# A change to a kernel

A Trainium2 kernel in raw Bass. Each change is traced through the code before it is run; then its result is given, and at the end why.

## The inputs

From the reference program:

~~~python
D_MODEL = 1024
BATCH = 1
SEQ = 1024
DEPTH = 1
N_MIXERS = 2
N_META = 16
CHUNK = 64
FRONT_PAD = CHUNK - N_META
MLSTM_HEADS = 4
MLSTM_DQK = 128
MLSTM_DV = 256
GLA_HEADS = 4
GLA_DK = 128
GLA_DV = 256
GLA_GATE_RANK = 16
GLA_TAU = 16.0
N_GROUPS = 4
EXPERTS_PER_GROUP = 8
N_EXPERTS = N_GROUPS * EXPERTS_PER_GROUP
TOP_K = 2
D_EXPERT = 512
MOE_BLOCK = 128
DEEPNORM_ALPHA = (2.0 * DEPTH) ** 0.25
DEEPNORM_BETA = (8.0 * DEPTH) ** -0.25
LN_EPS = 1e-5
NEG = -1e30
kernel_name = "hybrid_mlstm_gla_hier_moe_deepnorm"
~~~

The reference program's inputs, by name, type and shape:

~~~text
x: float32 [1, 1024, 1024]
meta_tokens: float32 [16, 1024]
l0_w_in: float32 [1024, 3080]
l0_b_gates: float32 [8]
l0_head_norm_w: float32 [1024]
l0_w_out: float32 [1024, 1024]
l0_ln1_g: float32 [1024]
l0_ln1_b: float32 [1024]
l0_w_group: float32 [1024, 4]
l0_b_group: float32 [4]
l0_w_router: float32 [1024, 32]
l0_b_router: float32 [32]
l0_w_gate: float32 [32, 1024, 512]
l0_w_up: float32 [32, 1024, 512]
l0_w_down: float32 [32, 512, 1024]
l0_ln2_g: float32 [1024]
l0_ln2_b: float32 [1024]
l1_w_in: float32 [1024, 3088]
l1_w_gate_up: float32 [16, 512]
l1_b_gate: float32 [512]
l1_head_norm_w: float32 [1024]
l1_w_out: float32 [1024, 1024]
l1_ln1_g: float32 [1024]
l1_ln1_b: float32 [1024]
l1_w_group: float32 [1024, 4]
l1_b_group: float32 [4]
l1_w_router: float32 [1024, 32]
l1_b_router: float32 [32]
l1_w_gate: float32 [32, 1024, 512]
l1_w_up: float32 [32, 1024, 512]
l1_w_down: float32 [32, 512, 1024]
l1_ln2_g: float32 [1024]
l1_ln2_b: float32 [1024]
~~~

## The kernel

This version passes the check below. Parts that the changes do not touch are left out, as marked.

~~~python
import concourse.bass as bass
from concourse import mybir
F32 = mybir.dt.float32
F32R = mybir.dt.float32r
BF16 = mybir.dt.bfloat16
I32 = mybir.dt.int32
U32 = mybir.dt.uint32
ALU = mybir.AluOpType
ACT = mybir.ActivationFunctionType
AX = mybir.AxisListType.X
P = 128
D = 1024
KC = D // P
NMETA = 16
T = 1040
L = 116
NT = 9
TP = L * NT
H = 4
DQ = 128
DV = 256
QSCALE = DQ ** -0.5
ALPHA = 2.0 ** 0.25
EPS = 1e-5
NEG = -1e30
GROUPS = 4
PER_GROUP = 8
NE = 32
FE = 512
FC = FE // P
PIECE = 4096
EXTRA = 16
ITEMS = NE + EXTRA
OUT_ROWS = T - NMETA
NF = OUT_ROWS // P
def wait(eng, sem, value):
    if isinstance(value, int) and value <= 0:
        return
    eng.wait_ge(sem, value)
def rows_of(eng, c):
    if isinstance(c, int):
        return slice(c * L, c * L + L)
    return bass.ds(eng.snap(c * L), L)
def build(nc, hcat, w_in, b_gates, head_norm_w, w_out, ln1_g, ln1_b, w_group, b_group, w_router,
          b_router, w_gate, w_up, w_down, ln2_g, ln2_b, out):
    dma_ok = nc.allow_non_contiguous_dma(reason="small parameter vectors and gate columns")
    dma_ok.__enter__()
    proj = nc.dram_tensor("proj", (TP, 3072), F32).ap()
    h1_dram = nc.dram_tensor("h1_rows", (TP, D), F32).ap()
    ys = nc.dram_tensor("expert_rows", (2 * T, D), F32).ap()
    wts_dram = nc.dram_tensor("pair_weights", (TP, 2), F32).ap()
    base = (nc.sbuf_base + 63) // 64 * 64
    cursor = [base]
    def at(name, shape, dt=F32):
        n = 1
        for s in shape[1:]:
            n *= s
        t = nc.alloc_sbuf_tensor_at(name, list(shape), dt, offset=cursor[0])
        cursor[0] += (n * (2 if dt == BF16 else 4) + 31) // 32 * 32
        assert cursor[0] <= nc.sbuf_usable_end, (name, cursor[0])
        return t
    stream_base = cursor[0]
    raw = [at(f"raw{s}", [P, PIECE]) for s in range(3)]
# ... lines 64 to 66 left out
    ident = at("ident", [P, P])
# ... lines 68 to 95 left out
    lg = at("lg", [P, NT, GROUPS + NE])
# ... lines 97 to 120 left out
    ew = at("ew", [P, H * L])
    sw = at("sw", [P, H * L])
    num = at("num", [P, H, DV + 1])
    cst = at("cst", [P, H, DV + 1])
    gt = at("gt", [P, H, DV])
    gated = at("gated", [P, H, DV])
    ohi = at("ohi", [P, KC, L], F32R)
    olo = at("olo", [P, KC, L], F32R)
    z1 = at("z1", [P, D])
    h1t = at("h1t", [P, D])
    h1T = at("h1T", [P, KC, L])
    g1 = at("g1", [P, D])
    b1 = at("b1", [P, D])
    wgr = at("wgr", [P, KC, GROUPS + NE])
    bgr = at("bgr", [P, GROUPS + NE])
    bst = at("bst", [P, H, 6])
    bmv = at("bmv", [P, H, 2])
    ep = at("ep", [P, 8, H])
    lst = at("lst", [P, 2, 6])
    lmv = at("lmv", [P, 4])
    cursor[0] = region
    route_base = cursor[0]
# ... lines 143 to 151 left out
    yt = [at(f"yt{i}", [P, D]) for i in range(2)]
    tix = [at(f"tix{i}", [P, 1], I32) for i in range(2)]
    dix = [at(f"dix{i}", [P, 1], I32) for i in range(2)]
    cursor[0] = route_base
    KN = 2 * NT
# ... lines 157 to 190 left out
    fmv = at("fmv", [P, 4])
    assert cursor[0] <= stream_end
    ps = [nc.alloc_psum_tensor(f"bank{i}", [P, 512], F32) for i in range(8)]
    S = {}
    def sem(name):
        if name not in S:
            S[name] = nc.alloc_semaphore(name)
        return S[name]
# ... lines 199 to 213 left out
    N = {n: sem(n) for n in names}
    def piece_src(g):
        w, c = (w_in, (4, 0, 1, 2, 3, 5)[g]) if g < 6 else (w_out, g - 6)
        return w[:, c * 512:(c + 1) * 512].rearrange("(p k) n -> p k n", k=KC)
    def landed_count(g):
        return 16 * (g // 3 + (g % 3 > 0))
# ... lines 220 to 223 left out
    def rows_load(eng, dst, src, s):
        eng.dma_start(dst[0:112], src[0:112]).then_inc(s, 16)
        eng.dma_start(dst[112:L], src[112:L]).then_inc(s, 16)
# ... lines 227 to 229 left out
    def _(sp):
        def load_piece(g):
            wait(sp, N["lo_done"], 2 * (g - 2))
            sp.dma_start(raw[g % 3][:].rearrange("p (k n) -> p k n", k=KC), piece_src(g)).then_inc(raw_landed[g % 3], 16)
        def load_expert(j, e, k):
            g_slot = (G0 + k) % 3
            wait(sp, N["lo_done"], j * 6 + 2 * (G0 + k - 2))
            src = (gate_w, up_w, down_w)[k]
            sp.dma_start(raw[g_slot][:], src[e, :, :] if isinstance(e, int) else src[bass.ds(e, 1), :, :].rearrange("e p n -> p (e n)")).then_inc(raw_landed[g_slot], 16)
        def load_x(n):
            wait(sp, N["xT_mm"], 2 * (n - 1))
            sp.dma_start(xt[n % 2][0:112, :], hcat[n * L:n * L + 112, :]).then_inc(xt_landed[n % 2], 16)
            sp.dma_start(xt[n % 2][112:L, :], hcat[n * L + 112:(n + 1) * L, :]).then_inc(xt_landed[n % 2], 16)
# ... lines 243 to 260 left out
        sp.wait_ge(N["gate_exp"], 1)
        sp.dma_start(g1[:], vec(ln1_g, P)).then_inc(N["params"], 16)
        sp.dma_start(b1[:], vec(ln1_b, P)).then_inc(N["params"], 16)
        sp.dma_start(wgr[:, :, 0:GROUPS], w_group.rearrange("(p k) n -> p k n", k=KC)).then_inc(N["params"], 16)
        sp.dma_start(wgr[:, :, GROUPS:], w_router.rearrange("(p k) n -> p k n", k=KC)).then_inc(N["params"], 16)
        sp.dma_start(bgr[:, 0:GROUPS], vec(b_group, P)).then_inc(N["params"], 16)
        sp.dma_start(bgr[:, GROUPS:], vec(b_router, P)).then_inc(N["params"], 16)
        def load_residual(c):
            rows = rows_of(sp, c)
            wait(sp, N["z_done"], c * 2)
            rows_load(sp, hres[0:L, :], hcat[rows, :], N["h_in"])
# ... lines 272 to 313 left out
    def _(pool):
# ... lines 315 to 333 left out
        def store(u, s, col):
            wait(pool, N["bank_free"], u + 4)
            n = s[1]
            pool.dma_start(proj[n * L:(n + 1) * L, col], stage[s[0]][0:L, :]).then_inc(N["stored"], 16)
            wait(pool, N["stored"], u * 16 + 16)
            pool.sem_inc(N["stage_free"], 1)
        for n in range(NT):
            store(n, (n % 3, n), slice(4 * 512, 5 * 512))
        with pool.Fori(0, 2) as i:
            for pos in range(2 * NT):
                store(i * 18 + (NT + pos), (pos % 3, pos % NT), bass.ds(pool.snap(i * 1024 + 512 * (pos // NT)), 512))
# ... lines 345 to 347 left out
        g.memset(vext[:, :, DV:DV + 1], 1.0).then_inc(N["ones_ready"], 1)
        def front(c):
            wait(pool, N["qk_in"], c * 32 + 32)
            wait(pool, N["t_mm"], c * 3)
            wait(pool, N["u_mm"], c * 4)
            cc = bass.ds(c, 1) if not isinstance(c, int) else slice(c, c + 1)
            wint = gexp[0:L, 0, cc, :].rearrange("p n h -> p (n h)").unsqueeze(2).to_broadcast([L, H, DQ])
            wsc = gexp[0:L, 2, cc, :].rearrange("p n h -> p (n h)").unsqueeze(2).to_broadcast([L, H, DQ])
            g.tensor_tensor(qs[0:L], qk[0:L, 0], wint, ALU.mult).then_inc(N["qs_done"], 1)
            g.tensor_tensor(ks[0:L], qk[0:L, 1], wsc, ALU.mult).then_inc(N["qs_done"], 1)
        def back(c):
            rows = rows_of(pool, c)
            wait(pool, N["ln_done"], c + 1)
            wait(pool, N["h1_stored"], c * 16)
            wait(pool, N["ht_mm"], c * 2)
            g.tensor_tensor(h1t[0:L, :], z1[0:L, :], g1[0:L, :], ALU.mult)
            pool.drain()
            g.tensor_tensor(h1t[0:L, :], h1t[0:L, :], b1[0:L, :], ALU.add).then_inc(N["h1_done"], 1)
            wait(pool, N["h1_done"], c + 1)
            pool.dma_start(h1_dram[rows, :], h1t[0:L, :]).then_inc(N["h1_stored"], 16)
        pool.wait_ge(N["params"], 16 * 9)
        front(0)
        front(1)
        front(2)
        back(0)
        with pool.Fori(2, NT - 1) as i:
            front(i + 1)
            back(i - 1)
        back(NT - 2)
        back(NT - 1)
        pool.wait_ge(N["lg_done"], NT)
        pool.wait_ge(N["h1_stored"], 16 * NT)
        g.iota(r_iota[:].bitcast(I32), [[1, P]], base=0, channel_multiplier=0)
        g.iota(r_thr[:].bitcast(I32), [[P, 8]], base=P, channel_multiplier=0)
        g.iota(r_kn[0:L, 0, :].rearrange("p (k n) -> p k n", k=2).bitcast(I32), [[1, 2], [2 * L, NT]], base=1, channel_multiplier=2)
        pool.drain()
        g.tensor_copy(r_iota[:], r_iota[:].bitcast(I32))
        g.tensor_copy(r_thr[:], r_thr[:].bitcast(I32))
        g.tensor_copy(r_kn[0:L, 1, :], r_kn[0:L, 0, :].bitcast(I32))
        g.memset(r_kn[0:L, 2, :], 1.0)
        pool.drain()
# ... lines 389 to 398 left out
        def gather(j, b):
            jj = slice(j, j + 1) if isinstance(j, int) else bass.ds(j, 1)
            wait(pool, gathered[b], (j - b) * 8)
            g.tensor_copy(tix[b][:], tokrow[:, jj])
            pool.drain()
            wait(pool, N["xgT_mm"], (j - 1) * 2 if not isinstance(j, int) or j > 1 else 0)
            pool.sem_inc(N["pool_passed"], 1)
            g.indirect_dma_start(xg[b][:], None, h1_dram[0:T, :], bass.IndirectOffsetOnAxis(tix[b][:].bitcast(U32), 0),
                                 bounds_check=last_token, oob_is_err=False).then_inc(gathered[b], 16)
        def scatter(j, b):
            jj = slice(j, j + 1) if isinstance(j, int) else bass.ds(j, 1)
            wait(pool, scattered[b], (j - b) * 8)
            g.tensor_copy(dix[b][:], dstrow[:, jj])
            pool.drain()
            wait(pool, N["y_cp"], j * 2 + 2)
            pool.sem_inc(N["pool_passed"], 1)
            g.indirect_dma_start(ys[0:2 * T, :], bass.IndirectOffsetOnAxis(dix[b][:].bitcast(U32), 0), yt[b][:], None,
                                 bounds_check=last_row, oob_is_err=False).then_inc(scattered[b], 16)
# ... lines 417 to 443 left out
    def _(act):
# ... lines 445 to 462 left out
        def x_hi(n):
            for q in (2 * n, 2 * n + 1):
                half = q % 2
                act.wait_ge(N["xT_mm"], q + 1)
                a.activation(xhi[:, 4 * half:4 * half + 4, n * L:(n + 1) * L], ps[4 + q % 4][:, 0:4 * L].rearrange("p (k t) -> p k t", k=4), ACT.Copy).then_inc(N["x_hi"], 1)
        def evac(u, s, func):
            wait(act, N["blk_mm"], u + 1)
            wait(act, N["stage_free"], u + 1)
            a.activation(stage[s][0:L, :], ps[s][0:L, :], func).then_inc(N["bank_free"], 1)
# ... lines 472 to 474 left out
        act.wait_ge(N["params"], 48)
        a.activation(wg_hi[:], wg_raw[:], ACT.Copy).then_inc(N["gate_l"], 1)
        for n in range(NT):
            if n + 2 < NT:
# ... lines 479 to 482 left out
        act.wait_ge(N["gate_l"], 2)
        a.activation(gtmp[0:L], glf[0:L], ACT.Exp, scale=-1.0).then_inc(N["gate_l"], 1)
        act.wait_ge(N["gate_l"], 4)
        a.activation(gtmp[0:L], gtmp[0:L], ACT.Ln).then_inc(N["gate_l"], 1)
# ... lines 487 to 497 left out
        hi(7)
        def front(c):
            L3 = lambda t: t[:, 0:H * L]
            wait(act, N["t_mm"], c * 3 + 1)
            wait(act, N["s_mm"], c)
            a.activation(L3(qT), ps[4][:, 0:H * L], ACT.Copy, scale=QSCALE).then_inc(N["t_cp"], 1)
            wait(act, N["t_mm"], c * 3 + 2)
            a.activation(L3(kT), ps[5][:, 0:H * L], ACT.Copy).then_inc(N["t_cp"], 1)
            wait(act, N["t_mm"], c * 3 + 3)
            wait(act, N["n_mm"], c * 4)
            a.activation(L3(qsT), ps[6][:, 0:H * L], ACT.Copy).then_inc(N["t_cp"], 1)
            wait(act, N["e_mm"], c + 1)
            wait(act, N["sw_done"], c)
            for h in range(H):
                bias = ga[0:L, c, h:h + 1] if isinstance(c, int) else ga[0:L, bass.ds(c, 1), h:h + 1].rearrange("p n h -> p (n h)")
                last = a.activation(ew[0:L, h * L:(h + 1) * L], ps[7][0:L, h * L:(h + 1) * L], ACT.Exp, bias=bias)
            last.then_inc(N["ew_done"], 1)
        def copy_num(c):
            wait(act, N["gt_done"], c)
            for h in range(H):
                wait(act, N["n_mm"], c * 4 + (h + 1))
                a.activation(num[0:L, h, :], ps[5 + h % 2][0:L, 0:DV + 1], ACT.Copy).then_inc(N["num_done"], 1)
        def tail(c):
            for q in range(2):
                wait(act, N["ht_mm"], c * 2 + (q + 1))
                wait(act, N["lg_mm"], c)
                a.activation(h1T[:, 4 * q:4 * q + 4, :], ps[2 + q][:, 0:4 * L].rearrange("p (k t) -> p k t", k=4), ACT.Copy).then_inc(N["ht_cp"], 1)
        def back_split(c):
            for q in range(2):
                wait(act, N["ot_mm"], c * 2 + (q + 1))
                wait(act, N["y_mm"], c * 2)
                a.activation(ohi[:, 4 * q:4 * q + 4, :], ps[q][:, 0:4 * L].rearrange("p (k t) -> p k t", k=4), ACT.Copy).then_inc(N["o_hi"], 1)
        def scale(c):
            wait(act, N["gt_done"], c + 1)
            wait(act, N["ot_mm"], c * 2)
            for h in range(H):
                last = a.activation(gated[0:L, h, :], gt[0:L, h, :], ACT.Copy, scale=ep[0:L, 5, h:h + 1])
            last.then_inc(N["gated_done"], 1)
        front(0)
        copy_num(0)
        scale(0)
        front(1)
        back_split(0)
        copy_num(1)
        scale(1)
        with act.Fori(2, NT) as i:
            front(i)
            back_split(i - 1)
            tail(i - 2)
            copy_num(i)
            scale(i)
        back_split(NT - 1)
        tail(NT - 2)
        tail(NT - 1)
        def hi_expert(j, k):
            slot = (G0 + k) % 3
            wait(act, raw_landed[slot], j * 16 + landed_count(G0 + k))
            used, per = ((N["g_mm"], 1), (N["u2_mm"], 1), (N["y2_mm"], 2))[k]
            wait(act, used, j * per)
            for part in range(2):
                c = slice(part * 2048, (part + 1) * 2048)
                a.activation(whi[k][:, c], raw[slot][:, c], ACT.Copy).then_inc(N["hi_done"], 1)
        def xg_hi(j, b):
            for q in range(2):
                wait(act, N["xgT_mm"], j * 2 + (q + 1))
                if q == 0:
                    wait(act, N["u2_mm"], j - 1)
                a.activation(xghi[b][:, 4 * q:4 * q + 4, :].rearrange("p k t -> p (k t)"), ps[q][:], ACT.Copy).then_inc(N["xg_hi"], 1)
        def mid(j):
            wait(act, N["g_mm"], j + 1)
            wait(act, N["gu_done"], j)
            a.activation(sg[:], ps[2][:], ACT.Silu).then_inc(N["silu_done"], 1)
            wait(act, N["guT_mm"], j + 1)
            wait(act, N["y2_mm"], j * 2)
            a.activation(ghi[:].rearrange("p k t -> p (k t)"), ps[4][:], ACT.Copy).then_inc(N["g_hi"], 1)
        def y_out(j, b):
            wait(act, scattered[b], (j - b) * 8)
            for q in range(2):
                wait(act, N["y2_mm"], j * 2 + (q + 1))
                a.activation(yt[b][:, q * 512:(q + 1) * 512], ps[5 + q][:], ACT.Copy).then_inc(N["y_cp"], 1)
        act.wait_ge(N["y_mm"], 2 * NT)
        hi_expert(0, 0)
# ... lines 580 to 587 left out
        def item(j, b, last=False):
            if not last:
                hi_expert(j + 1, 0)
                xg_hi(j + 1, 1 - b)
            mid(j)
            if not last:
                hi_expert(j + 1, 1)
            y_out(j, b)
            if not last:
                hi_expert(j + 1, 2)
# ... lines 598 to 604 left out
        for n in range(NF):
            b = n % 2
            act.wait_ge(y_landed[b], 32 * (n // 2 + 1))
            wait(act, N["f_out_done"], n - 1)
            a.activation(zz[b][:], hh[b][:], ACT.Copy, scale=ALPHA).then_inc(N["y0_done"], 1)
    @block.vector
    def _(dve):
        v = nc.vector
        tt, ts, stt = v.tensor_tensor, v.tensor_scalar, v.scalar_tensor_tensor
        def rsqrt(y, x, tmp):
            ts(x, x, EPS, None, ALU.add)
            dve.drain()
            ts(y.bitcast(I32), x.bitcast(I32), 1, None, ALU.logical_shift_right)
            dve.drain()
            ts(y.bitcast(I32), y.bitcast(I32), -1.0, float(0x5F3759DF), ALU.mult, ALU.add)
            dve.drain()
            for _ in range(3):
                tt(tmp, y, y, ALU.mult)
                dve.drain()
                stt(tmp, tmp, -0.5, x, ALU.mult, ALU.mult)
                dve.drain()
                stt(y, tmp, 1.5, y, ALU.add, ALU.mult)
                dve.drain()
        def lo(g):
            for part in range(2):
                wait(dve, N["hi_done"], 2 * g + part + 1)
                if g < 6:
                    c = slice(part * 2048, (part + 1) * 2048)
                    last = tt(wlo[g % 2][:, c], raw[g % 3][:, c], whi[g % 2][:, c].bitcast(F32), ALU.subtract)
                else:
                    for k in range(4 * part, 4 * part + 4):
                        c = slice(k * 512, (k + 1) * 512)
                        last = stt(wlo[g % 2][:, c], raw[g % 3][:, c], hnw[:, k:k + 1], whi[g % 2][:, c].bitcast(F32), ALU.mult, ALU.subtract)
                last.then_inc(N["lo_done"], 1)
        def x_lo(n):
            for q in (2 * n, 2 * n + 1):
                half = q % 2
                dve.wait_ge(N["x_hi"], q + 1)
                cols = (slice(None), slice(4 * half, 4 * half + 4), slice(n * L, (n + 1) * L))
                tt(xlo[cols], ps[4 + q % 4][:, 0:4 * L].rearrange("p (k t) -> p k t", k=4), xhi[cols].bitcast(F32), ALU.subtract).then_inc(N["x_lo"], 1)
        x_lo(0)
        lo(0)
        x_lo(1)
        dve.wait_ge(N["gate_l"], 1)
        tt(wg_lo[:], wg_raw[:], wg_hi[:].bitcast(F32), ALU.subtract).then_inc(N["gate_mm"], 1)
        for n in range(2, NT):
            x_lo(n)
# ... lines 652 to 655 left out
        dve.drain()
        stt(glf[0:L], gts[0:L, :, H:2 * H], -1.0, gts[0:L, :, H:2 * H], ALU.mult, ALU.max).then_inc(N["gate_l"], 1)
        dve.wait_ge(N["gate_l"], 3)
        ts(gtmp[0:L], gtmp[0:L], 1.0, None, ALU.add).then_inc(N["gate_l"], 1)
        dve.wait_ge(N["gate_l"], 5)
        stt(glf[0:L], gts[0:L, :, H:2 * H], 0.0, gtmp[0:L], ALU.min, ALU.subtract).then_inc(N["a_rows"], 1)
        for g in range(2, 6):
            lo(g)
        dve.wait_ge(N["b_mm"], 1)
        v.tensor_copy(gb[0:L].rearrange("p n h -> p (n h)"), ps[6][0:L, 0:NT * H])
        dve.drain()
        tt(ga[0:L], gts[0:L, :, 0:H], gb[0:L], ALU.subtract).then_inc(N["a_rows"], 1)
        dve.wait_ge(N["aT_mm"], 1)
        v.tensor_copy(at_[:, 0:4, :].rearrange("p n t -> p (n t)"), ps[6][0:H, 0:4 * L])
# ... lines 670 to 688 left out
        mlast = gmc[:, :, NT:2 * NT].rearrange("p h n -> p n h")
        tt(garg[0:L, 0], mprev[0:L], gcm[0:L], ALU.subtract)
        stt(garg[0:L, 1], gb[0:L], -1.0, gcm[0:L], ALU.mult, ALU.subtract)
        tt(garg[0:L, 2], ga[0:L], mlast[0:L], ALU.subtract)
        tt(warg[:], mprev, mlast, ALU.subtract).then_inc(N["m_rows"], 1)
        dve.wait_ge(N["m_rows"], 3)
        ts(gexp[0:L, 0], gexp[0:L, 0], QSCALE, None, ALU.mult).then_inc(N["gate_exp"], 1)
        lo(7)
        v.memset(cst[:], 0.0).then_inc(N["c_done"], 1)
        def front(c):
            wait(dve, N["s_mm"], c + 1)
            wait(dve, N["ew_done"], c + 1)
            wait(dve, N["n_mm"], c * 4)
            tt(sw[0:L, :], ps[4][0:L, 0:H * L], ew[0:L, :], ALU.mult).then_inc(N["sw_done"], 1)
        def state(c):
            cc = slice(c, c + 1) if isinstance(c, int) else bass.ds(c, 1)
            dve.drain()
            for h in range(H):
                wait(dve, N["u_mm"], c * 4 + (h + 1))
                stt(cst[:, h, :], cst[:, h, :], wprev[:, cc, h:h + 1].rearrange("p n h -> p (n h)"), ps[(7, 0)[h % 2]][:, 0:DV + 1], ALU.mult, ALU.add).then_inc(N["c_done"], 1)
        def tail(c):
            wait(dve, N["lg_mm"], c + 1)
            cc = slice(c, c + 1) if isinstance(c, int) else bass.ds(c, 1)
            tt(lg[0:L, cc, :].rearrange("p n g -> p (n g)"), ps[5][0:L, 0:GROUPS + NE], bgr[0:L, :], ALU.add).then_inc(N["lg_done"], 1)
        def back_split(c):
            for q in range(2):
                wait(dve, N["o_hi"], c * 2 + (q + 1))
                s = slice(4 * q, 4 * q + 4)
                tt(olo[:, s, :], ps[q][:, 0:4 * L].rearrange("p (k t) -> p k t", k=4), ohi[:, s, :].bitcast(F32), ALU.subtract).then_inc(N["o_lo"], 1)
        def head_norm(c):
            cc = slice(c, c + 1) if isinstance(c, int) else bass.ds(c, 1)
            wait(dve, N["num_done"], c * 4 + 4)
            for h in range(H):
                v.bn_stats(bst[0:L, h, :], num[0:L, h, 0:DV])
            den = num[0:L, :, DV:DV + 1].rearrange("p h o -> p (h o)")
            stt(ep[0:L, 0, :], den, -1.0, den, ALU.mult, ALU.max)
            dve.drain()
            for h in range(H):
                v.bn_aggr(bmv[0:L, h, :], bst[0:L, h, :])
            tt(ep[0:L, 1, :], ep[0:L, 0, :], gexp[0:L, 1, cc, :].rearrange("p n h -> p (n h)"), ALU.max)
            dve.drain()
            v.reciprocal(ep[0:L, 2, :], ep[0:L, 1, :])
            dve.drain()
            tt(ep[0:L, 3, :], ep[0:L, 2, :], ep[0:L, 2, :], ALU.mult)
            dve.drain()
            tt(ep[0:L, 4, :], ep[0:L, 3, :], bmv[0:L, :, 1:2].rearrange("p h o -> p (h o)"), ALU.mult)
            dve.drain()
            rsqrt(ep[0:L, 6, :], ep[0:L, 4, :], ep[0:L, 7, :])
            wait(dve, N["gated_done"], c)
            tt(ep[0:L, 5, :], ep[0:L, 6, :], ep[0:L, 2, :], ALU.mult)
            wait(dve, N["o_in"], c * 32 + 32)
            for h in range(H):
                last = stt(gt[0:L, h, :], num[0:L, h, 0:DV], bmv[0:L, h, 0:1], osig[0:L, h, :], ALU.subtract, ALU.mult)
            last.then_inc(N["gt_done"], 1)
        def residual(c, q):
            s = slice(q * 512, (q + 1) * 512)
            if q == 0:
                wait(dve, N["h_in"], c * 32 + 32)
                wait(dve, N["h1_done"], c)
            wait(dve, N["y_mm"], c * 2 + (q + 1))
            stt(z1[0:L, s], hres[0:L, s], ALPHA, ps[2 + q][0:L, :], ALU.mult, ALU.add).then_inc(N["z_done"], 1)
        def norm(c):
            dve.drain()
            for q in range(2):
                v.bn_stats(lst[0:L, q, :], z1[0:L, q * 512:(q + 1) * 512])
            dve.drain()
            v.bn_aggr(lmv[0:L, 0:2], lst[0:L, :, :].rearrange("p a b -> p (a b)"))
            dve.drain()
            rsqrt(lmv[0:L, 2:3], lmv[0:L, 1:2], lmv[0:L, 3:4])
            ts(z1[0:L, :], z1[0:L, :], lmv[0:L, 0:1], lmv[0:L, 2:3], ALU.subtract, ALU.mult).then_inc(N["ln_done"], 1)
        front(0)
        state(0)
        head_norm(0)
        dve.wait_ge(N["params"], 16 * 9)
        front(1)
        back_split(0)
        residual(0, 0)
        state(1)
        head_norm(1)
        residual(0, 1)
        norm(0)
        with dve.Fori(2, NT) as i:
            front(i)
            back_split(i - 1)
            tail(i - 2)
            residual(i - 1, 0)
            state(i)
            head_norm(i)
            residual(i - 1, 1)
            norm(i - 1)
        back_split(NT - 1)
        tail(NT - 2)
        residual(NT - 1, 0)
        residual(NT - 1, 1)
        norm(NT - 1)
        tail(NT - 1)
        def lo_expert(j, k):
            slot = (G0 + k) % 3
            for part in range(2):
                c = slice(part * 2048, (part + 1) * 2048)
                wait(dve, N["hi_done"], j * 6 + (2 * (G0 + k) + part + 1))
                tt(wlo[k][:, c], raw[slot][:, c], whi[k][:, c].bitcast(F32), ALU.subtract).then_inc(N["lo_done"], 1)
        lo_expert(0, 0)
        lo_expert(0, 1)
        dve.wait_ge(N["r_arg"], 1)
        dve.wait_ge(N["lg_done"], NT)
        def over_last(ap, k):
            return ap.unsqueeze(2).to_broadcast([ap.shape[0], ap.shape[1], k])
        def over_mid(ap, k):
            return ap.unsqueeze(1).to_broadcast([ap.shape[0], k, ap.shape[1]])
        def red(out, in_, op):
            v.tensor_reduce(out, in_, AX, op)
        i4 = over_mid(r_iota[0:L, 0:GROUPS], NT)
        i8 = over_mid(r_iota[0:L, 0:PER_GROUP], NT)
        gl = lg[0:L, :, 0:GROUPS]
        sc = lambda k: r_s[0:L, k, :]
        red(sc(0), gl, ALU.max)
        dve.drain()
        tt(r_eq4[0:L], gl, over_last(sc(0), GROUPS), ALU.is_lt)
        tt(r_g4[0:L], gl, over_last(sc(0), GROUPS), ALU.subtract)
        dve.drain()
        stt(r_eq4[0:L], r_eq4[0:L], 64.0, i4, ALU.mult, ALU.add)
# ... lines 811 to 822 left out
        for k in range(2):
# ... lines 824 to 833 left out
            if k == 0:
                stt(r_in[0:L], r_oh8[0:L, 0], -3e38, r_in[0:L], ALU.mult, ALU.add)
                dve.drain()
        tt(sc(5), sc(3), sc(2), ALU.subtract).then_inc(N["r_arg"], 1)
        oh5 = r_oh[0:L].rearrange("p (k n) (g e) -> p k n g e", k=2, g=GROUPS)
        for k in range(2):
# ... lines 840 to 916 left out
        dve.drain()
        ts(tokrow[:], dstrow[:], 1, None, ALU.arith_shift_right).then_inc(N["routed"], 1)
        def xg_lo(j, b):
            for q in range(2):
                wait(dve, N["xg_hi"], j * 2 + (q + 1))
                s = slice(4 * q, 4 * q + 4)
                tt(xglo[b][:, s, :].rearrange("p k t -> p (k t)"), ps[q][:], xghi[b][:, s, :].rearrange("p k t -> p (k t)").bitcast(F32), ALU.subtract).then_inc(N["xg_lo"], 1)
        def times_up(j):
            wait(dve, N["silu_done"], j + 1)
            wait(dve, N["u2_mm"], j + 1)
            tt(gu[:], sg[:], ps[3][:], ALU.mult).then_inc(N["gu_done"], 1)
        def hidden_lo(j):
            wait(dve, N["g_hi"], j + 1)
            tt(glo[:].rearrange("p k t -> p (k t)"), ps[4][:], ghi[:].rearrange("p k t -> p (k t)").bitcast(F32), ALU.subtract).then_inc(N["g_lo"], 1)
        lo_expert(0, 2)
        xg_lo(0, 0)
        pairs_m1 = dve.value_load(npm1[0:1, 0:1], min_val=NE // 2 - 1, max_val=ITEMS // 2 - 1)
        def item(j, b, last=False):
            if not last:
                lo_expert(j + 1, 0)
            times_up(j)
            if not last:
                xg_lo(j + 1, 1 - b)
            hidden_lo(j)
            if not last:
                lo_expert(j + 1, 1)
                lo_expert(j + 1, 2)
        item(0, 0)
        item(1, 1)
        with dve.Fori(1, pairs_m1) as i:
            item(i * 2, 0)
            item(i * 2 + 1, 1)
# ... lines 949 to 951 left out
        for n in range(NF):
            b = n % 2
            dve.wait_ge(N["y0_done"], n + 1)
            stt(zz[b][:], yy[b][:, 0, :], wts2[:, n, 0:1], zz[b][:], ALU.mult, ALU.add)
            dve.drain()
            stt(zz[b][:], yy[b][:, 1, :], wts2[:, n, 1:2], zz[b][:], ALU.mult, ALU.add).then_inc(N["fsum_done"], 1)
            dve.drain()
            for q in range(2):
                v.bn_stats(fst[:, q, :], zz[b][:, q * 512:(q + 1) * 512])
            dve.drain()
            v.bn_aggr(fmv[:, 0:2], fst[:].rearrange("p a b -> p (a b)"))
            dve.drain()
            rsqrt(fmv[:, 2:3], fmv[:, 1:2], fmv[:, 3:4])
            ts(zz[b][:], zz[b][:], fmv[:, 0:1], fmv[:, 2:3], ALU.subtract, ALU.mult).then_inc(N["fnorm_done"], 1)
    @block.tensor
    def _(pe):
        t = nc.tensor
        def mm3(out, lh, ll, rh, rl, first, last):
            t.matmul(out, lh, rh, start=first, stop=False)
            t.matmul(out, lh, rl, start=False, stop=False)
            return t.matmul(out, ll, rh, start=False, stop=last)
        pe.wait_ge(N["consts"], 1)
        def x_T(n):
            pe.wait_ge(xt_landed[n % 2], 32 * (n // 2 + 1))
            xv = xt[n % 2][:].rearrange("p (m k) -> p k m", k=KC)
            for half in range(2):
                q = 2 * n + half
                wait(pe, N["x_lo"], q - 3)
                for k in range(4):
                    last = t.transpose(ps[4 + q % 4][:, k * L:(k + 1) * L], xv[0:L, 4 * half + k, :], ident[0:L, 0:L])
                last.then_inc(N["xT_mm"], 1)
        def project(u, n, s, slot):
            wh = whi[slot][:].rearrange("p (k n) -> p k n", k=KC)
            wl = wlo[slot][:].rearrange("p (k n) -> p k n", k=KC)
            wait(pe, N["bank_free"], u + 1)
            c = slice(n * L, (n + 1) * L)
            for k in range(KC):
                last = mm3(ps[s][0:L, :], xhi[:, k, c], xlo[:, k, c], wh[:, k, :], wl[:, k, :], k == 0, k == KC - 1)
            last.then_inc(N["blk_mm"], 1)
        def gates(n):
            c = slice(n * L, (n + 1) * L)
            for k in range(KC):
                last = mm3(ps[3][0:L, n * 8:(n + 1) * 8], xhi[:, k, c], xlo[:, k, c], wg_hi[:, k, :], wg_lo[:, k, :], k == 0, k == KC - 1)
            if n == NT - 1:
                last.then_inc(N["gate_mm"], 1)
# ... lines 997 to 1013 left out
        def sums_of_log_f():
            pe.wait_ge(N["a_rows"], 1)
            t.matmul(ps[6][0:L, 0:NT * H], upto[0:L, :], glf[0:L].rearrange("p n h -> p (n h)"), start=True, stop=True).then_inc(N["b_mm"], 1)
        def a_by_head_0():
            pe.wait_ge(N["a_rows"], 2)
            for n in range(8):
                last = t.transpose(ps[6 + n // 4][0:H, (n % 4) * L:(n % 4 + 1) * L], ga[0:L, n, :], ident[0:L, 0:L])
            last.then_inc(N["aT_mm"], 1)
        def a_by_head_1():
            pe.wait_ge(N["aT_mm"], 2)
            t.transpose(ps[6][0:H, 0:L], ga[0:L, 8, :], ident[0:L, 0:L])
            for n in range(NT):
                last = t.matmul(ps[6][0:H, 480 + n:481 + n], glf[0:L, n, :], ones[0:L, 0:1], start=True, stop=True)
            last.then_inc(N["aT_mm"], 1)
        def maxima():
            pe.wait_ge(N["m_rows"], 1)
            for n in range(NT):
                t.transpose(ps[6][0:L, n * H:(n + 1) * H], cm[:, n, :], ident[0:H, 0:H])
            for h in range(H):
                last = t.matmul(ps[7][:, h * 2 * NT:(h + 1) * 2 * NT], selpos[:, h, :], mcl[:], start=True, stop=True)
            last.then_inc(N["mb_mm"], 1)
# ... lines 1035 to 1040 left out
        def transposes(c):
            wait(pe, N["qk_in"], c * 32 + 32)
            wait(pe, N["sw_done"], c)
            wait(pe, N["num_done"], c * 4)
            for h in range(H):
                last = t.transpose(ps[4][:, h * L:(h + 1) * L], qk[0:L, 0, h, :], ident[0:L, 0:L])
            last.then_inc(N["t_mm"], 1)
            for h in range(H):
                last = t.transpose(ps[5][:, h * L:(h + 1) * L], qk[0:L, 1, h, :], ident[0:L, 0:L])
            last.then_inc(N["t_mm"], 1)
            wait(pe, N["qs_done"], c * 2 + 2)
            for h in range(H):
                last = t.transpose(ps[6][:, h * L:(h + 1) * L], qs[0:L, h, :], ident[0:L, 0:L])
            last.then_inc(N["t_mm"], 1)
        def scores(c):
            wait(pe, N["c_done"], c * 4 + 1)
            for h in range(H):
                rhs = cm[:, c, :] if isinstance(c, int) else cm[:, bass.ds(c, 1), :].rearrange("p n t -> p (n t)")
                out_h = ps[7][0:L, h * L:(h + 1) * L]
                t.matmul(out_h, identb[0:L, :], maskb[0:L, :], start=True, stop=False)
                last = t.matmul(out_h, selneg[:, h, 0:L], rhs, start=False, stop=True)
            last.then_inc(N["e_mm"], 1)
            wait(pe, N["t_cp"], c * 3 + 2)
            for h in range(H):
                last = t.matmul(ps[4][0:L, h * L:(h + 1) * L], kT[:, h * L:(h + 1) * L], qT[:, h * L:(h + 1) * L], start=True, stop=True)
            last.then_inc(N["s_mm"], 1)
        def attend(c):
            wait(pe, N["sw_done"], c + 1)
            wait(pe, N["t_cp"], c * 3 + 3)
            wait(pe, N["v_in"], c * 32 + 32)
            wait(pe, N["lg_done"], c - 1)
            wait(pe, N["o_lo"], c * 2)
            if isinstance(c, int) and c == 0:
                pe.wait_ge(N["ones_ready"], 1)
            for h in range(H):
                wait(pe, N["num_done"], c * 4 + (h - 1))
                t.matmul(ps[5 + h % 2][0:L, 0:DV + 1], sw[0:L, h * L:(h + 1) * L], vext[0:L, h, :], start=True, stop=False)
                t.matmul(ps[5 + h % 2][0:L, 0:DV + 1], qsT[:, h * L:(h + 1) * L], cst[:, h, :], start=False, stop=True).then_inc(N["n_mm"], 1)
                wait(pe, N["c_done"], c * 4 + h)
                t.matmul(ps[(7, 0)[h % 2]][:, 0:DV + 1], ks[0:L, h, :], vext[0:L, h, :], start=True, stop=True).then_inc(N["u_mm"], 1)
        def gated_T(c):
            wait(pe, N["gated_done"], c + 1)
            wait(pe, N["c_done"], c * 4 + 5)
            gv = gated[:].rearrange("p h d -> p (h d)").rearrange("p (m k) -> p k m", k=KC)
            for q in range(2):
                for k in range(4):
                    last = t.transpose(ps[q][:, k * L:(k + 1) * L], gv[0:L, 4 * q + k, :], ident[0:L, 0:L])
                last.then_inc(N["ot_mm"], 1)
        def tail(c, i):
            wait(pe, N["h1_done"], c + 1)
            hv = h1t[:].rearrange("p (m k) -> p k m", k=KC)
            for q in range(2):
                for k in range(4):
                    last = t.transpose(ps[2 + q][:, k * L:(k + 1) * L], hv[0:L, 4 * q + k, :], ident[0:L, 0:L])
                last.then_inc(N["ht_mm"], 1)
            wait(pe, N["ht_cp"], c * 2 + 2)
            wait(pe, N["t_cp"], i * 3 + 3)
            if isinstance(i, int):
                wait(pe, N["num_done"], 4 * NT)
            for k in range(KC):
                last = t.matmul(ps[5][0:L, 0:GROUPS + NE], h1T[:, k, :], wgr[:, k, :], start=k == 0, stop=k == KC - 1)
            last.then_inc(N["lg_mm"], 1)
        def out_half(c, q):
            wait(pe, N["o_lo"], c * 2 + 2)
            wait(pe, N["z_done"], c * 2 + q - 1)
            wh = whi[q][:].rearrange("p (k n) -> p k n", k=KC)
            wl = wlo[q][:].rearrange("p (k n) -> p k n", k=KC)
            for k in range(KC):
                last = mm3(ps[2 + q][0:L, :], ohi[:, k, :], olo[:, k, :], wh[:, k, :], wl[:, k, :], k == 0, k == KC - 1)
            last.then_inc(N["y_mm"], 1)
        pe.wait_ge(N["bank_free"], 3 + 6 * NT)
        pe.wait_ge(N["gate_exp"], 1)
        transposes(0)
        scores(0)
        attend(0)
        transposes(1)
        scores(1)
        gated_T(0)
        pe.wait_ge(N["lo_done"], 2 * G0)
        out_half(0, 0)
        attend(1)
        out_half(0, 1)
        pe.wait_ge(N["params"], 16 * 9)
        with pe.Fori(2, NT) as i:
            transposes(i)
            scores(i)
            gated_T(i - 1)
            tail(i - 2, i)
            out_half(i - 1, 0)
            attend(i)
            out_half(i - 1, 1)
        gated_T(NT - 1)
        tail(NT - 2, NT - 1)
        out_half(NT - 1, 0)
        out_half(NT - 1, 1)
        tail(NT - 1, NT - 1)
        pe.wait_ge(N["r_hot"], 1)
        t.matmul(ps[2][0:L, 0:NT * NE], beforeb[0:L, :], r_a[0:L, 0:NT, :].rearrange("p n e -> p (n e)"), start=True, stop=False)
        t.matmul(ps[2][0:L, 0:NT * NE], onesb[0:L, 0:L], r_acum[0:L, 0:NT, :].rearrange("p n e -> p (n e)"), start=False, stop=True)
        t.matmul(ps[3][:, 0:NE], onesb[0:L, :], r_acum[0:L, NT, :], start=True, stop=True).then_inc(N["rk_mm"], 1)
        pe.wait_ge(N["r_rhs_done"], 1)
        for q in range(2 * NT):
            last = t.matmul(ps[2][:, 0:ITEMS], r_ohr[0:L, q, :], r_rhs[0:L, q, :], start=q == 0, stop=q == 2 * NT - 1)
        last.then_inc(N["v_mm"], 1)
        def rows_T(j, b):
            wait(pe, gathered[b], (j - b) * 8 + 16)
            wait(pe, N["xg_lo"], j * 2)
            xv = xg[b][:].rearrange("p (m k) -> p k m", k=KC)
            for q in range(2):
                for k in range(4):
                    last = t.transpose(ps[q][:, k * P:(k + 1) * P], xv[:, 4 * q + k, :], ident[:])
                last.then_inc(N["xgT_mm"], 1)
        def item(j, b, last_item=False):
            def up_or_gate(k, bank):
                wait(pe, N["lo_done"], j * 6 + 2 * (G0 + k + 1))
                wh = whi[k][:].rearrange("p (k n) -> p k n", k=KC)
                wl = wlo[k][:].rearrange("p (k n) -> p k n", k=KC)
                for kk in range(KC):
                    last = mm3(ps[bank][:], xghi[b][:, kk, :], xglo[b][:, kk, :], wh[:, kk, :], wl[:, kk, :], kk == 0, kk == KC - 1)
                return last
            wait(pe, N["xg_lo"], j * 2 + 2)
            wait(pe, N["silu_done"], j)
# ... lines 1163 to 1195 left out
_INS = ["w_in", "b_gates", "head_norm_w", "w_out", "ln1_g", "ln1_b", "w_group", "b_group", "w_router",
        "b_router", "w_gate", "w_up", "w_down", "ln2_g", "ln2_b"]
def kernel(x, meta_tokens, **params):
# ... lines 1199 to 1205 left out
    args = [nc.dram_tensor("hcat", rows.shape, F32, kind="ExternalInput").ap()]
    for name in _INS:
        arrays["l0_" + name] = np.ascontiguousarray(params["l0_" + name])
        args.append(nc.dram_tensor("l0_" + name, arrays["l0_" + name].shape, F32, kind="ExternalInput").ap())
    out = nc.dram_tensor("out", (OUT_ROWS, D), F32, kind="ExternalOutput").ap()
# ... lines 1211 to 1214 left out
~~~

## The check

Each version is built for the chip and then run in the instruction-level simulator with its race detector on. The run must end, and the outputs must be finite and agree with the reference within bounds. A version can fail by a data race, a semaphore race, a deadlock, NaN or inf, wrong values, a read of memory that it has not written, or a refusal by the build. The simulator fills memory that was never written with NaN and refuses most reads of bytes that still belong to an earlier tile.

## Change 1, to the kernel above

~~~diff
--- before.py
+++ after.py
@@ -37,6 +37,8 @@
     if isinstance(value, int) and value <= 0:
         return
     eng.wait_ge(sem, value)
+def is_tile(c):
+    return not isinstance(c, int) or 0 <= c < NT
 def rows_of(eng, c):
     if isinstance(c, int):
         return slice(c * L, c * L + L)
@@ -127,6 +129,7 @@
     ohi = at("ohi", [P, KC, L], F32R)
     olo = at("olo", [P, KC, L], F32R)
     z1 = at("z1", [P, D])
+    z1n = at("z1n", [P, D])
     h1t = at("h1t", [P, D])
     h1T = at("h1T", [P, KC, L])
     g1 = at("g1", [P, D])
@@ -360,21 +363,24 @@
             wait(pool, N["ln_done"], c + 1)
             wait(pool, N["h1_stored"], c * 16)
             wait(pool, N["ht_mm"], c * 2)
-            g.tensor_tensor(h1t[0:L, :], z1[0:L, :], g1[0:L, :], ALU.mult)
+            g.tensor_tensor(h1t[0:L, :], z1n[0:L, :], g1[0:L, :], ALU.mult)
             pool.drain()
             g.tensor_tensor(h1t[0:L, :], h1t[0:L, :], b1[0:L, :], ALU.add).then_inc(N["h1_done"], 1)
             wait(pool, N["h1_done"], c + 1)
             pool.dma_start(h1_dram[rows, :], h1t[0:L, :]).then_inc(N["h1_stored"], 16)
         pool.wait_ge(N["params"], 16 * 9)
+        def body(i):
+            if is_tile(i - 2):
+                back(i - 2)
+            if is_tile(i + 1):
+                front(i + 1)
         front(0)
-        front(1)
-        front(2)
-        back(0)
-        with pool.Fori(2, NT - 1) as i:
-            front(i + 1)
-            back(i - 1)
-        back(NT - 2)
-        back(NT - 1)
+        for i in range(3):
+            body(i)
+        with pool.Fori(3, NT - 1) as i:
+            body(i)
+        for i in range(NT - 1, NT + 2):
+            body(i)
         pool.wait_ge(N["lg_done"], NT)
         pool.wait_ge(N["h1_stored"], 16 * NT)
         g.iota(r_iota[:].bitcast(I32), [[1, P]], base=0, channel_multiplier=0)
@@ -517,11 +523,11 @@
             for h in range(H):
                 wait(act, N["n_mm"], c * 4 + (h + 1))
                 a.activation(num[0:L, h, :], ps[5 + h % 2][0:L, 0:DV + 1], ACT.Copy).then_inc(N["num_done"], 1)
-        def tail(c):
+        def h1_T(c):
             for q in range(2):
                 wait(act, N["ht_mm"], c * 2 + (q + 1))
                 wait(act, N["lg_mm"], c)
-                a.activation(h1T[:, 4 * q:4 * q + 4, :], ps[2 + q][:, 0:4 * L].rearrange("p (k t) -> p k t", k=4), ACT.Copy).then_inc(N["ht_cp"], 1)
+                a.activation(h1T[:, 4 * q:4 * q + 4, :], ps[5 + q][:, 0:4 * L].rearrange("p (k t) -> p k t", k=4), ACT.Copy).then_inc(N["ht_cp"], 1)
         def back_split(c):
             for q in range(2):
                 wait(act, N["ot_mm"], c * 2 + (q + 1))
@@ -533,22 +539,22 @@
             for h in range(H):
                 last = a.activation(gated[0:L, h, :], gt[0:L, h, :], ACT.Copy, scale=ep[0:L, 5, h:h + 1])
             last.then_inc(N["gated_done"], 1)
-        front(0)
-        copy_num(0)
-        scale(0)
-        front(1)
-        back_split(0)
-        copy_num(1)
-        scale(1)
-        with act.Fori(2, NT) as i:
-            front(i)
-            back_split(i - 1)
-            tail(i - 2)
-            copy_num(i)
-            scale(i)
-        back_split(NT - 1)
-        tail(NT - 2)
-        tail(NT - 1)
+        def body(i):
+            if is_tile(i):
+                front(i)
+            if is_tile(i - 1):
+                scale(i - 1)
+                back_split(i - 1)
+            if is_tile(i - 3):
+                h1_T(i - 3)
+            if is_tile(i):
+                copy_num(i)
+        for i in range(3):
+            body(i)
+        with act.Fori(3, NT) as i:
+            body(i)
+        for i in range(NT, NT + 3):
+            body(i)
         def hi_expert(j, k):
             slot = (G0 + k) % 3
             wait(act, raw_landed[slot], j * 16 + landed_count(G0 + k))
@@ -625,6 +631,19 @@
                 dve.drain()
                 stt(y, tmp, 1.5, y, ALU.add, ALU.mult)
                 dve.drain()
+        def rsqrt_column(y, x, tmp):
+            ts(x, x, EPS, None, ALU.add)
+            dve.drain()
+            ts(y.bitcast(I32), x.bitcast(I32), 1, None, ALU.logical_shift_right)
+            ts(x, x, -0.5, None, ALU.mult)
+            dve.drain()
+            ts(y.bitcast(I32), y.bitcast(I32), -1.0, float(0x5F3759DF), ALU.mult, ALU.add)
+            dve.drain()
+            for _ in range(3):
+                stt(tmp, y, y, x, ALU.mult, ALU.mult)
+                dve.drain()
+                stt(y, tmp, 1.5, y, ALU.add, ALU.mult)
+                dve.drain()
         def lo(g):
             for part in range(2):
                 wait(dve, N["hi_done"], 2 * g + part + 1)
@@ -706,10 +725,10 @@
             for h in range(H):
                 wait(dve, N["u_mm"], c * 4 + (h + 1))
                 stt(cst[:, h, :], cst[:, h, :], wprev[:, cc, h:h + 1].rearrange("p n h -> p (n h)"), ps[(7, 0)[h % 2]][:, 0:DV + 1], ALU.mult, ALU.add).then_inc(N["c_done"], 1)
-        def tail(c):
+        def logits(c):
             wait(dve, N["lg_mm"], c + 1)
             cc = slice(c, c + 1) if isinstance(c, int) else bass.ds(c, 1)
-            tt(lg[0:L, cc, :].rearrange("p n g -> p (n g)"), ps[5][0:L, 0:GROUPS + NE], bgr[0:L, :], ALU.add).then_inc(N["lg_done"], 1)
+            tt(lg[0:L, cc, :].rearrange("p n g -> p (n g)"), ps[1][0:L, 0:GROUPS + NE], bgr[0:L, :], ALU.add).then_inc(N["lg_done"], 1)
         def back_split(c):
             for q in range(2):
                 wait(dve, N["o_hi"], c * 2 + (q + 1))
@@ -744,44 +763,44 @@
             s = slice(q * 512, (q + 1) * 512)
             if q == 0:
                 wait(dve, N["h_in"], c * 32 + 32)
-                wait(dve, N["h1_done"], c)
             wait(dve, N["y_mm"], c * 2 + (q + 1))
             stt(z1[0:L, s], hres[0:L, s], ALPHA, ps[2 + q][0:L, :], ALU.mult, ALU.add).then_inc(N["z_done"], 1)
-        def norm(c):
+        def row_stats(c):
             dve.drain()
             for q in range(2):
                 v.bn_stats(lst[0:L, q, :], z1[0:L, q * 512:(q + 1) * 512])
-            dve.drain()
+        def norm(c):
             v.bn_aggr(lmv[0:L, 0:2], lst[0:L, :, :].rearrange("p a b -> p (a b)"))
             dve.drain()
-            rsqrt(lmv[0:L, 2:3], lmv[0:L, 1:2], lmv[0:L, 3:4])
-            ts(z1[0:L, :], z1[0:L, :], lmv[0:L, 0:1], lmv[0:L, 2:3], ALU.subtract, ALU.mult).then_inc(N["ln_done"], 1)
-        front(0)
-        state(0)
-        head_norm(0)
+            rsqrt_column(lmv[0:L, 2:3], lmv[0:L, 1:2], lmv[0:L, 3:4])
+            wait(dve, N["h1_done"], c)
+            ts(z1n[0:L, :], z1[0:L, :], lmv[0:L, 0:1], lmv[0:L, 2:3], ALU.subtract, ALU.mult).then_inc(N["ln_done"], 1)
+        def body(i):
+            if is_tile(i):
+                front(i)
+            if is_tile(i - 2):
+                residual(i - 2, 1)
+                row_stats(i - 2)
+            if is_tile(i - 1):
+                back_split(i - 1)
+            if is_tile(i - 2):
+                dve.drain()
+                norm(i - 2)
+            if is_tile(i - 1):
+                residual(i - 1, 0)
+            if is_tile(i - 3):
+                logits(i - 3)
+            if is_tile(i):
+                state(i)
+                head_norm(i)
+        body(0)
         dve.wait_ge(N["params"], 16 * 9)
-        front(1)
-        back_split(0)
-        residual(0, 0)
-        state(1)
-        head_norm(1)
-        residual(0, 1)
-        norm(0)
-        with dve.Fori(2, NT) as i:
-            front(i)
-            back_split(i - 1)
-            tail(i - 2)
-            residual(i - 1, 0)
-            state(i)
-            head_norm(i)
-            residual(i - 1, 1)
-            norm(i - 1)
-        back_split(NT - 1)
-        tail(NT - 2)
-        residual(NT - 1, 0)
-        residual(NT - 1, 1)
-        norm(NT - 1)
-        tail(NT - 1)
+        for i in range(1, 3):
+            body(i)
+        with dve.Fori(3, NT) as i:
+            body(i)
+        for i in range(NT, NT + 3):
+            body(i)
         def lo_expert(j, k):
             slot = (G0 + k) % 3
             for part in range(2):
@@ -961,7 +980,7 @@
             dve.drain()
             v.bn_aggr(fmv[:, 0:2], fst[:].rearrange("p a b -> p (a b)"))
             dve.drain()
-            rsqrt(fmv[:, 2:3], fmv[:, 1:2], fmv[:, 3:4])
+            rsqrt_column(fmv[:, 2:3], fmv[:, 1:2], fmv[:, 3:4])
             ts(zz[b][:], zz[b][:], fmv[:, 0:1], fmv[:, 2:3], ALU.subtract, ALU.mult).then_inc(N["fnorm_done"], 1)
     @block.tensor
     def _(pe):
@@ -1068,7 +1087,6 @@
             wait(pe, N["sw_done"], c + 1)
             wait(pe, N["t_cp"], c * 3 + 3)
             wait(pe, N["v_in"], c * 32 + 32)
-            wait(pe, N["lg_done"], c - 1)
             wait(pe, N["o_lo"], c * 2)
             if isinstance(c, int) and c == 0:
                 pe.wait_ge(N["ones_ready"], 1)
@@ -1081,24 +1099,29 @@
         def gated_T(c):
             wait(pe, N["gated_done"], c + 1)
             wait(pe, N["c_done"], c * 4 + 5)
+            wait(pe, N["lg_done"], c - 2)
             gv = gated[:].rearrange("p h d -> p (h d)").rearrange("p (m k) -> p k m", k=KC)
             for q in range(2):
                 for k in range(4):
                     last = t.transpose(ps[q][:, k * L:(k + 1) * L], gv[0:L, 4 * q + k, :], ident[0:L, 0:L])
                 last.then_inc(N["ot_mm"], 1)
-        def tail(c, i):
+        def h1_T(c, i):
+            if is_tile(i):
+                wait(pe, N["t_cp"], i * 3 + 3)
+            else:
+                wait(pe, N["num_done"], 4 * NT)
+                wait(pe, N["ht_cp"], c * 2)
             wait(pe, N["h1_done"], c + 1)
             hv = h1t[:].rearrange("p (m k) -> p k m", k=KC)
             for q in range(2):
                 for k in range(4):
-                    last = t.transpose(ps[2 + q][:, k * L:(k + 1) * L], hv[0:L, 4 * q + k, :], ident[0:L, 0:L])
+                    last = t.transpose(ps[5 + q][:, k * L:(k + 1) * L], hv[0:L, 4 * q + k, :], ident[0:L, 0:L])
                 last.then_inc(N["ht_mm"], 1)
+        def logits(c):
             wait(pe, N["ht_cp"], c * 2 + 2)
-            wait(pe, N["t_cp"], i * 3 + 3)
-            if isinstance(i, int):
-                wait(pe, N["num_done"], 4 * NT)
+            wait(pe, N["lg_done"], c)
             for k in range(KC):
-                last = t.matmul(ps[5][0:L, 0:GROUPS + NE], h1T[:, k, :], wgr[:, k, :], start=k == 0, stop=k == KC - 1)
+                last = t.matmul(ps[1][0:L, 0:GROUPS + NE], h1T[:, k, :], wgr[:, k, :], start=k == 0, stop=k == KC - 1)
             last.then_inc(N["lg_mm"], 1)
         def out_half(c, q):
             wait(pe, N["o_lo"], c * 2 + 2)
@@ -1110,30 +1133,30 @@
             last.then_inc(N["y_mm"], 1)
         pe.wait_ge(N["bank_free"], 3 + 6 * NT)
         pe.wait_ge(N["gate_exp"], 1)
-        transposes(0)
-        scores(0)
-        attend(0)
-        transposes(1)
-        scores(1)
-        gated_T(0)
+        def body(i):
+            if is_tile(i):
+                transposes(i)
+                scores(i)
+            if is_tile(i - 3):
+                h1_T(i - 3, i)
+            if is_tile(i - 1):
+                gated_T(i - 1)
+                out_half(i - 1, 0)
+            if is_tile(i - 3):
+                logits(i - 3)
+            if is_tile(i):
+                attend(i)
+            if is_tile(i - 1):
+                out_half(i - 1, 1)
+        body(0)
         pe.wait_ge(N["lo_done"], 2 * G0)
-        out_half(0, 0)
-        attend(1)
-        out_half(0, 1)
+        for i in range(1, 3):
+            body(i)
         pe.wait_ge(N["params"], 16 * 9)
-        with pe.Fori(2, NT) as i:
-            transposes(i)
-            scores(i)
-            gated_T(i - 1)
-            tail(i - 2, i)
-            out_half(i - 1, 0)
-            attend(i)
-            out_half(i - 1, 1)
-        gated_T(NT - 1)
-        tail(NT - 2, NT - 1)
-        out_half(NT - 1, 0)
-        out_half(NT - 1, 1)
-        tail(NT - 1, NT - 1)
+        with pe.Fori(3, NT) as i:
+            body(i)
+        for i in range(NT, NT + 3):
+            body(i)
         pe.wait_ge(N["r_hot"], 1)
         t.matmul(ps[2][0:L, 0:NT * NE], beforeb[0:L, :], r_a[0:L, 0:NT, :].rearrange("p n e -> p (n e)"), start=True, stop=False)
         t.matmul(ps[2][0:L, 0:NT * NE], onesb[0:L, 0:L], r_acum[0:L, 0:NT, :].rearrange("p n e -> p (n e)"), start=False, stop=True)
~~~

### Trace

1. The hunks, in order.
 - `is_tile` helper: true for any register index, or for 0 to 8.
 - `z1n`: new [128, 1024] fp32 tile, 4096 bytes per partition, ahead of `h1t`.
 - Pool: `back` reads `z1n`; `body(i)` is back(i-2) then front(i+1).
 - ACT: `h1_T` reads banks 5/6 instead of 2/3; body is front(i), scale(i-1), back_split(i-1), h1_T(i-3), copy_num(i).
 - DVE: `rsqrt_column`; logits read bank 1; norm is split and writes `z1n`; a new body, and the final norm uses `rsqrt_column`.
 - PE: attend loses its `lg_done` wait, gated_T gains one; h1_T writes 5/6, logits write bank 1; a new body.

2. Coverage of the loops. Pool runs front(0), body 0 to 2, Fori 3..7, body 8..10. Fronts are 0,1,2,3 then 4..8; backs are 0, 1..5, 6,7,8. At i=7 the dynamic front is 8, still a tile; body(8) skips front(9). ACT, DVE and PE run 0..2, 3..8, 9..11: with offset 3 the last is tile 8. Each of the nine chunks occurs once per stage.

3. Who writes `z1n` before Pool reads it? norm(c) does `ts(z1n[0:L, :], z1[0:L, :], ...)` and increments `ln_done`; Pool waits `ln_done` c+1. Overwriting is held by `wait(dve, N["h1_done"], c)`, so back(c-1) has finished reading. This replaces the wait removed from `residual`, where only DVE now touches `z1`. The following residual(i-1,0) overwrites the first half of `z1` after the ts that reads it, on the same strict-FIFO engine. This is a read followed by a write, so the stale-read hazard of the Trainium skill's VectorE page, which concerns read-after-write, does not arise.

4. Statistics. residual(i-2,1) is followed by a drain in `row_stats`; `lst` is written, back_split runs, then `dve.drain()`, then bn_aggr. The first half of `z1` came from the preceding body. Both orders are closed.

5. Is `rsqrt_column` right? x becomes var+eps; drain; the shift seeds y from x; x then becomes -0.5(var+eps); drain. tmp = (y*y)*x, drain, y = (tmp+1.5)*y. That is Newton's step with the same factor. The scalar `y` is [P,1] fp32, legal, and in0, in1 and out are single-column tiles in SBUF. Each value is drained before it is used as a scalar. This form is called only with one-column slices: `lmv[0:L, ...]` and `fmv[...]`. The four-head `ep` call keeps the older function.

6. Banks 5/6 on PE in body(i). transposes(i) fill them; h1_T(i-3) waits `t_cp` 3i+3, so ACT's reads are over. At i=3 that is 12. logits(i-3) waits `ht_cp` 2(i-3)+2, so attend(i), later in PE order, finds both halves copied. transposes(i+1) wait `num_done` 4(i+1). In the drain, i=9: `num_done` 36 and `ht_cp` 12 before h1_T(6). Closed at both ends.

7. Bank 1. gated_T(i-1) writes it, ACT and DVE read it, and out_half(i-1,0) waits `o_lo` 2i before logits(i-3) write it. DVE then reads and raises `lg_done` to i-2. gated_T(i) waits `lg_done` i-2: exactly that one. At i=3: logits(0), `lg_done` 1; gated_T(3) waits 1. In bodies 10 and 11, logits wait `lg_done` 7 and 8. This covers the wait removed from attend, which had guarded bank 5.

8. Banks 0, 2, 3, 7. Attend(i) waits `o_lo` 2i before head 1 writes bank 0; gated_T waits `c_done` 4(i-1)+5, all of state(i-1). out_half(i-1,0) waits `z_done` 2i-3, raised by residual(i-2,0) in DVE body(i-1). out_half(i-1,1) waits 2i-2, from residual(i-2,1), near the start of DVE body(i). For i=3 these are 3 and 4. h1_T no longer uses banks 2/3. The increments come in the order (0,0),(0,1),(1,0), matching the counts. Scores into bank 7 wait `c_done` 4i+1.

9. Can the four engines lock, taking i=3?
 - PE transposes(3) need `qs_done` 8, Pool front(3) in body(2); that needs `u_mm` 12, attend(2), already issued.
 - DVE front(3) needs `s_mm` 4; residual(1,1) needs `y_mm` 4 from PE body(2).
 - ACT scale(2) needs `gt_done` 3, from DVE body(2), giving `gated_done` 3 and gated_T(2).
 - PE h1_T(0) needs `h1_done` 1, back(0) in Pool body(2), which needs `ln_done` 1 from DVE body(2).
 - norm(1) needs `h1_done` 1. back(1) needs `ln_done` 2 and `ht_mm` 2, then front(4) needs attend(3).
 - head_norm(3) needs `gated_done` 3 and copy_num(3), after attend(3).
 No cycle among these four.
 At the end: norm(8) in body(10) needs `h1_done` 8, back(7), needing `ht_mm` 14 from h1_T(6) in PE body(9), which needs `h1_done` 7. back(8) needs `ht_mm` 16 from h1_T(7). h1_T(8) then needs `h1_done` 9. It unwinds.

10. SP. `load_residual(c)` waits `z_done` 2c, now raised by residual(c-1,1) in DVE body(c+1), after front(c+1). That needs qk(c+1) to have landed. If SP queued qk(c+1) behind residual c, SP would block for ever; if it queues residual i-1 with chunk i, the loads suffice. The issue loop is in left-out lines 272 to 313, so this is not settled.

11. `ohi`: ACT back_split(i-1) waits `y_mm` 2(i-1), from PE body(i-1). `h1T`: ACT waits `lg_mm` c, the previous logits. `gated`: scale waits `ot_mm` 2(i-1). `num`: copy_num(i) waits `gt_done` i. `ep` row 5: head_norm waits `gated_done` c before rewriting. All hold with scale moved one body later.

12. Space and aliasing. The 4096 extra bytes shift `h1t` to `lmv` upward within a region that later tiles reuse. `region` and the neighbours are left out, so neither the total nor the overlay can be formed. Router scratch is written by Pool only after `lg_done` 9 and `h1_stored` 144, and ACT's expert copies wait `y_mm` 18.

13. Weighing. The printed lines show no certain fault. The riskiest new access is the logits matmul into bank 1, closed by out_half's `o_lo` wait and gated_T's `wait(pe, N["lg_done"], c - 2)`. The remaining risk is a hang through the unseen SP load order, then the unseen layout. The forecast is a pass.

Verdict before the run: it passes the check (chance of passing: 70 in 100).

### Result

The version failed with a data race.

~~~text
RaceCondition: Single-core race (core 0)
WRITE(z1_117) without proper synchronization with prior op READ(z1_117) which is DVE instruction #177, but this WRITE is only synchronized with DVE instructions through #176.
Prior Instruction I-2230 : DVE TensorScalarPtr out=[dt.float32@z1n_118_set:[[1024, 116], [1, 1024]]] in=[dt.float32@z1_117_set:[[1024, 116], [1, 1024]], dt.float32@lmv_129_set:[[4, 116], [1, 1]], dt.float32@lmv_129_set+2:[[4, 116], [1, 1]]] op0=AluOpType.subtract reverse0=False op1=AluOpType.mult reverse1=False apply_transpose=False is_tensor_scalar_addr=False is_scalar_tensor_tensor=False is_tensor_tensor_scan=False negate_second_output=False  update:S[ln_done]++1
Current Instruction I-2233 : DVE TensorScalarPtr wait:S[y_mm]>=3 out=[dt.float32@z1_117_set:[[1024, 116], [1, 512]]] in=[dt.float32@hres_103_set:[[1024, 116], [1, 512]], 1.189207115002721, dt.float32@bank2_set:[[512, 116], [1, 512]]] op0=AluOpType.mult reverse0=False op1=AluOpType.add reverse1=False apply_transpose=False is_tensor_scalar_addr=False is_scalar_tensor_tensor=True is_tensor_tensor_scan=False negate_second_output=False  update:S[z_done]++1
~~~

## Trying a fix

Prior I-2230, DVE instruction #177, is norm(0)'s last `ts`, reading all of `z1`. Current I-2233 waits `y_mm` 3, so it is residual(1, 0) in body(2), overwriting columns 0 to 511; DVE is synchronized only through #176. Step 3 wrongly trusted queue order for this read before write. The change removed `wait(dve, N["h1_done"], c)` from `residual`; through Pool it had also ordered the preceding `ts`. `y_mm` comes from PE and does not order that read. A repair must supply completion of norm(c-1): `ln_done` equals c then. Waiting on it in residual(c, 0) also protects the second half, and leaves Pool out. `rsqrt_column` has the same unsynchronized pair: the shift reads `x`, then `ts(x, x, -0.5, ...)` overwrites it; a drain closes that.

~~~diff
--- before.py
+++ after.py
@@ -636,4 +636,5 @@
             dve.drain()
             ts(y.bitcast(I32), x.bitcast(I32), 1, None, ALU.logical_shift_right)
+            dve.drain()
             ts(x, x, -0.5, None, ALU.mult)
             dve.drain()
@@ -764,4 +765,5 @@
             if q == 0:
                 wait(dve, N["h_in"], c * 32 + 32)
+                wait(dve, N["ln_done"], c)
             wait(dve, N["y_mm"], c * 2 + (q + 1))
             stt(z1[0:L, s], hres[0:L, s], ALPHA, ps[2 + q][0:L, :], ALU.mult, ALU.add).then_inc(N["z_done"], 1)
~~~

The increment counted by `ln_done` c belongs to the reading `ts`, issued earlier on DVE, so the new wait orders the overwrite and cannot form a cycle. At c=0 it is skipped; at c=1 it asks for 1. The drain separates the seed's read from the scaling, and neither line takes space. Reaching residual(1, 0) suggests that the unseen loads feed chunk 2 in time. Later unseen layout or a hidden race remains the risk; a pass is likelier. Chance of passing: 84 in 100.

The patched version passed the check.

The run confirms that the patched version, which was not run on a chip, passes the check. The `ln_done` wait cures the reported fault: `residual(c, 0)` starts only after `norm(c-1)` has completed. The drain adds order inside `rsqrt_column` and was not tested alone. The first run had passed through that pair in `norm(0)` without a report, so the drain's need is not proven.

## Why change 1 failed

The message refuses this pair: the write of `z1` is not synchronized with the earlier read of it, although both run on DVE. Before the change, `residual` waited `h1_done` c, which Pool's `back(c-1)` raises only after `ln_done` c. In `norm`, ahead of the `ts`, that wait guards only `z1n`.

The VectorE page of the Trainium skill measures stale read-after-write and draws a flush after input consumption, but adds that an unheld op starts earlier. Neither version was run on a chip, so what this write-after-read would do there is not shown.

The trace in hindsight. Step 3 went wrong. It reached the exact pair, "residual(i-1,0) overwrites the first half of `z1` after the ts that reads it, on the same strict-FIFO engine", and closed it because the stale-read hazard concerns read-after-write. Queue order was taken as completion order, and a hazard named for read-after-write as leave to skip the opposite order. Asking which increment shows the `ts` complete would have led to `ln_done` c. Step 3 credited the moved `wait(dve, N["h1_done"], c)` only with guarding Pool's read, so its claim that this "replaces the wait removed from `residual`" was false. Step 13 carried the error on in "The printed lines show no certain fault", and named the logits matmul as the riskiest access instead.

Step 5 did not ask about a similar neighbour: in `rsqrt_column` the shift reads `x` and `ts(x, x, -0.5, ...)` then rewrites it, with no drain between them in the failing version. The printed evidence does not explain why that pair went unreported.

Step 10's possible SP hang did not occur in the patched version, which keeps that order. The loop ranges of step 2 hold, as do the semaphore values of steps 6 to 8.

To carry over. When a semaphore wait is moved or removed, list every access it ordered, including this engine's own earlier reads. For a VectorE overwrite after a read, name the wait or drain that shows the read complete, not the queue order.
